# A change to a kernel

A Trainium2 kernel in Tile. Each change is traced through the code before it is run; then its result is given, and at the end why.

## The inputs

From the reference program:

~~~python
D_MODEL = 1024
BATCH = 1
SEQ = 512
DEPTH = 2
GRID_W = 64
CTX_LEN = 256
RET_HEADS = 4
RET_DK = 64
RET_DV = 128
RET_CHUNK = 128
RET_QK_W = RET_HEADS * RET_DK
RET_V_W = RET_HEADS * RET_DV
NA_HEADS = 8
NA_DH = 64
NA_KH = 8
NA_KW = 16
NA_W = NA_HEADS * NA_DH
MLA_HEADS = 8
MLA_Q_RANK = 256
MLA_KV_RANK = 256
MLA_NOPE = 64
MLA_ROPE = 32
MLA_DV = 64
MLA_V_W = MLA_HEADS * MLA_DV
D_FF = 4 * D_MODEL
ROPE_BASE = 10000.0
Q_BLOCK = 128
EPS = 1e-5
DEEPNORM_ALPHA = (2 * DEPTH) ** 0.25
DEEPNORM_BETA = (8 * DEPTH) ** -0.25
IN_SPLITS = (RET_QK_W, RET_QK_W, RET_V_W, RET_V_W, RET_V_W, NA_W, NA_W, NA_W,
             MLA_Q_RANK, MLA_KV_RANK, MLA_ROPE, D_MODEL, D_MODEL, D_MODEL)
IN_WIDTH = sum(IN_SPLITS)
kernel_name = 'hybrid_retention_natten_mla_dit_block'
_drawn_inputs = setup_inputs
def setup_inputs(seed: int = 0) -> dict:
    key = jax.random.key(seed)
    ks = jax.random.split(key, 24)
    f32 = jnp.float32
    L = DEPTH
    D = D_MODEL
    def nrm(k, shape, s):
        return s * jax.random.normal(k, shape, f32)
    base_decay = -(5.0 + jnp.arange(RET_HEADS, dtype=f32)) * float(np.log(2.0))
    return {
        'x': nrm(ks[0], (BATCH, SEQ, D), 1.0),
        'c': nrm(ks[1], (BATCH, D), 1.0),
        'ctx': nrm(ks[2], (BATCH, CTX_LEN, D), 1.0),
        'c_ctx': nrm(ks[3], (D,), 1.0),
        'w_ada': nrm(ks[4], (L, D, 6 * D), 0.5 * D ** -0.5),
        'b_ada': nrm(ks[5], (L, 6 * D), 0.01),
        'w_in': nrm(ks[6], (L, D, IN_WIDTH), D ** -0.5),
        'ret_log_decay': base_decay + nrm(ks[7], (L, 2, RET_HEADS), 0.1),
        'ret_gn_gain': 1.0 + nrm(ks[8], (L, RET_V_W), 0.02),
        'na_rpb': nrm(ks[9], (L, NA_HEADS, 2 * NA_KH - 1, 2 * NA_KW - 1), 0.1),
        'mla_q_norm': 1.0 + nrm(ks[10], (L, MLA_Q_RANK), 0.02),
        'mla_w_qup': nrm(ks[11], (L, MLA_Q_RANK, MLA_HEADS * (MLA_NOPE + MLA_ROPE)), MLA_Q_RANK ** -0.5),
        'mla_kv_norm': 1.0 + nrm(ks[12], (L, MLA_KV_RANK), 0.02),
        'mla_w_kvup': nrm(ks[13], (L, MLA_KV_RANK, MLA_HEADS * (MLA_NOPE + MLA_DV)), MLA_KV_RANK ** -0.5),
        'w_branch_ret': nrm(ks[14], (L, RET_V_W, D), DEEPNORM_BETA * RET_V_W ** -0.5),
        'w_branch_na': nrm(ks[15], (L, NA_W, D), DEEPNORM_BETA * NA_W ** -0.5),
        'w_branch_mla': nrm(ks[16], (L, MLA_V_W, D), DEEPNORM_BETA * MLA_V_W ** -0.5),
        'w_out': nrm(ks[17], (L, D, D), DEEPNORM_BETA * D ** -0.5),
        'w_ff1': nrm(ks[18], (L, D, D_FF), D ** -0.5),
        'w_ff2': nrm(ks[19], (L, D_FF, D), DEEPNORM_BETA * D_FF ** -0.5),
        'ln_gain': 1.0 + nrm(ks[20], (L, 2, D), 0.02),
        'ln_bias': nrm(ks[21], (L, 2, D), 0.01),
    }
def setup_inputs(seed=0):
    import zlib
    import numpy as np
    out = dict(_drawn_inputs(seed))
    spreads = {}
    factors = {'ctx': 5.032,
     'c_ctx': 4.182,
     'b_ada': 6.997,
     'ret_log_decay': 26.352,
     'ret_gn_gain': 8.0,
     'na_rpb': 64.0,
     'mla_q_norm': 8.0,
     'mla_w_qup': 8.0,
     'mla_kv_norm': 8.0,
     'mla_w_kvup': 5.608,
     'w_branch_na': 5.199,
     'w_branch_mla': 5.796,
     'ln_bias': 2.685}
    for name, (base, spread) in spreads.items():
        noise = np.random.default_rng([zlib.crc32(name.encode()), seed]).standard_normal(out[name].shape)
        drawn = base * np.exp(spread * noise) if base else spread * noise
        out[name] = jnp.asarray(drawn.astype(out[name].dtype))
    for name, factor in factors.items():
        out[name] = (out[name] * factor).astype(out[name].dtype)
    return out
~~~

## The kernel

This version passes the check below. Parts that the changes do not touch are left out, as marked.

~~~python
import math
from contextlib import ExitStack
import concourse.bass as bass
import concourse.tile as tile
from concourse import mybir
from concourse._compat import with_exitstack
F32 = mybir.dt.float32
F32R = mybir.dt.float32r
BF16 = mybir.dt.bfloat16
AF = mybir.ActivationFunctionType
ALU = mybir.AluOpType
AX = mybir.AxisListType.X
PSUM = bass.MemoryType.PSUM
DEPTH = 2
D = 1024
KT = D // 128
NX = 512
NZ = 256
GW = 64
EPS = 1e-5
ALPHA = (2 * DEPTH) ** 0.25
NEG = -1.0e30
MLA_SCALE = 96.0 ** -0.5
N_DBL = 30
N_SGL = 13
N_PT = 2
N_FT = 3
N_IDLE = 16
N_PIN = 38
OPEN_SPARE = True
OPEN_W = 1024
OPEN_ACT = True
N_W = 3
W_DVE = 512
PACE = (0.12, 0.2, 0.3, 0.4, 1.0, 0.05)
WANT = ((4.0, 2.0, 6.0, 8.0), (4.0, 2.0, 6.0, 8.0))
RET_LAGS = ((0, 1, 3), (0, 1, 3))
class Units:
    def __init__(self):
        self.index = {}
        self.blocks = []
    def add(self, key, block):
        self.index[key] = len(self.blocks)
        self.blocks.append(block)
OFF = {}
# ... lines 46 to 71 left out
    def fm(w):
        k = w.shape[0] // 128
        return w.reshape(k, 128, w.shape[1]).transpose(1, 0, 2).reshape(128, -1)
# ... lines 75 to 77 left out
        def put(key, block):
            out[idx[(l,) + key], :, : block.shape[1]] = block
# ... lines 80 to 114 left out
SP_BADA, SP_GN, SP_QN, SP_KN, SP_LNG, SP_LNB, SP_LD = 0, 48, 52, 54, 56, 72, 88
SP_N = 96
# ... lines 117 to 119 left out
    def col(v):
        return v.reshape(-1, 128).T
# ... lines 122 to 130 left out
NA_START = (0, 8, 24, 32)
# ... lines 132 to 144 left out
TAB_N = 9
def tables():
    import numpy as np
    def ang(rot):
        t = np.arange(NX)
        n = rot // 4
        inv = (np.float32(10000.0) ** (-2.0 * np.arange(n, dtype=np.float32) / np.float32(rot // 2))).astype(np.float32)
        row, col = (t // GW).astype(np.float32), (t % GW).astype(np.float32)
        a = np.concatenate([row[:, None] * inv, col[:, None] * inv], axis=-1).astype(np.float32)
        return np.cos(a).T.astype(np.float32), np.sin(a).T.astype(np.float32)
# ... lines 155 to 174 left out
class Fill:
    def __init__(self):
        self.urgent = []
        self.jobs = []
        self.credit = 0.0
        self.after = None
    def step(self):
        for queue in (self.urgent, self.jobs):
            while queue:
                c = next(queue[0], None)
                if c is not None:
                    if self.after:
                        self.after(c)
                    return c
                queue.pop(0)
        return None
    def feed(self, want):
        self.credit += want
        while self.credit > 0:
            c = self.step()
            if c is None:
                self.credit = 0.0
                return
            self.credit -= c
    def finish(self, gen):
        if gen in self.urgent:
            self.urgent.remove(gen)
        for _ in gen:
            pass
    def rest(self):
        while self.step() is not None:
            pass
class Pending:
    def __init__(self):
        self.queue = []
    def add(self, gen):
        self.queue.append(gen)
    def step(self):
        while self.queue:
            if next(self.queue[0], "end") != "end":
                return
            self.queue.pop(0)
    def rest(self):
        while self.queue:
            self.step()
def cost(columns):
    return columns / 2400.0
@with_exitstack
def block_kernel(ctx, tc, xT, zT, cond, wu, sp, bias, tab, out):
    nc = tc.nc
    IDX = unit_index()
    const = ctx.enter_context(tc.tile_pool(name="const", bufs=1))
    dbls = ctx.enter_context(tc.tile_pool(name="dbls", bufs=N_DBL))
    sgls = ctx.enter_context(tc.tile_pool(name="sgls", bufs=N_SGL))
    pts_ = ctx.enter_context(tc.tile_pool(name="pts", bufs=N_PT))
    fts = ctx.enter_context(tc.tile_pool(name="fts", bufs=N_FT))
    wraw = ctx.enter_context(tc.tile_pool(name="wraw", bufs=3))
    graw = ctx.enter_context(tc.tile_pool(name="graw", bufs=1))
    wsp = ctx.enter_context(tc.tile_pool(name="wsp", bufs=N_W))
    small = ctx.enter_context(tc.tile_pool(name="small", bufs=4))
    dram = ctx.enter_context(tc.tile_pool(name="dram", bufs=1, space=bass.MemoryType.DRAM))
    ps_d = ctx.enter_context(tc.tile_pool(name="ps_d", bufs=3, space=PSUM))
    ps_s = ctx.enter_context(tc.tile_pool(name="ps_s", bufs=1, space=PSUM))
    ps_t = ctx.enter_context(tc.tile_pool(name="ps_t", bufs=1, space=PSUM))
    ps_o = ctx.enter_context(tc.tile_pool(name="ps_o", bufs=1, space=PSUM))
    count = [0]
    def nm(s):
        count[0] += 1
        return f"{s}_{count[0]}"
    def dbl(s="d"):
        return dbls.tile([128, 1024], F32, tag="dbl", name=nm(s))
    def sgl(s="s"):
        return sgls.tile([128, 512], F32, tag="sgl", name=nm(s))
    def ft(s="f"):
        return fts.tile([128, 512], F32, tag="ft", name=nm(s))
    def bank_d():
        return ps_d.tile([128, 512], F32, tag="pd", name=nm("pd"))
    def bank_s():
        return ps_s.tile([128, 1024], F32, tag="pss", name=nm("pss"))
    def bank_t():
        return ps_t.tile([128, 1024], F32, tag="pst", name=nm("pst"))
    def bank_o():
        return ps_o.tile([128, 512], F32, tag="pso", name=nm("pso"))
    class Turns:
        def __init__(self, alloc):
            self.alloc, self.left = alloc, []
        def __call__(self):
            if not self.left:
                t = self.alloc()
                self.left = [t[:, :512], t[:, 512:]]
            return self.left.pop(0)
    def tiny(n=4):
        return small.tile([128, 8], F32, tag="tiny", bufs=12, name=nm("tiny"))[:, :n]
    def R(ap):
        return ap.bitcast(F32R)
    act, dve, pool, pe, sync = nc.scalar, nc.vector, nc.gpsimd, nc.tensor, nc.sync
    fill, pend = Fill(), Pending()
    def hi_of(dst, src, scale=1.0):
        act.activation(R(dst), src, AF.Copy, scale=scale)
    def lo_of(dst, src, hi, eng=None):
        (eng or dve).tensor_tensor(R(dst), src, hi, op=ALU.subtract)
    pins = [N_PIN]
    def fetch_in(dst, src):
        i = sync.dma_start(dst, src)
        if pins[0] > 0:
            pins[0] -= 1
            tc.keep_in_program_order(i)
    spt = []
    for l in range(DEPTH):
        t = const.tile([128, SP_N], F32, name=f"sp{l}")
        sync.dma_start(t, sp[l])
        spt.append(t)
    ctab = const.tile([128, 136], F32, name="ctab")
    sync.dma_start(ctab, tab[7, :, :136])
    ident = ctab[:, :128]
    half = const.tile([128, 4], F32, name="half")
    dve.memset(half, -0.5)
    ones = const.tile([128, 1], F32, name="ones")
    dve.memset(ones, 1.0 / D)
    def load(*key, spare=False):
        raw = dbl("wraw") if spare else wraw.tile([128, 1024], F32, tag="wraw", name=nm("wraw"))
        fetch_in(raw, wu[IDX[key]])
        return raw
    def weight(*key, own=False, spare=False, w_dve=W_DVE):
        raw = load(*key, spare=spare)
        if own:
            w = (dbl("w"), dbl("w"))
        else:
            t = wsp.tile([128, 2, 1024], F32, tag="wsp", name=nm("wsp"))
            w = (t[:, 0], t[:, 1])
        hi_of(w[0], raw)
        for eng, cols in ((dve, slice(0, w_dve)), (pool, slice(w_dve, 1024))):
            if cols.start < cols.stop:
                lo_of(w[1][:, cols], raw[:, cols], w[0][:, cols], eng)
        return w
    def weight_part(key, off, n):
        raw = sgl("wpr")[:, :n]
        fetch_in(raw, wu[IDX[key]][:, off : off + n])
        w = (dbl if n > 256 else sgl)("wp").rearrange("p (t n) -> p t n", t=2)
        w = (w[:, 0, :n], w[:, 1, :n])
        hi_of(w[0], raw)
        lo_of(w[1], raw, w[0])
        return w
    def mm3(ps, a, b, start, stop):
        pe.matmul(ps, R(a[0]), R(b[0]), start=start, stop=False)
        pe.matmul(ps, R(a[0]), R(b[1]), start=False, stop=False)
        pe.matmul(ps, R(a[1]), R(b[0]), start=False, stop=stop)
    def cut(pair, cols):
        return (pair[0][:, cols], pair[1][:, cols])
    def fm(ps, w, off, h, ks, nk):
        for k in ks:
            o = off + 128 * k
            mm3(ps, cut(w, slice(o, o + 128)), h[k], k == 0, k == nk - 1)
    def fm_groups(w, off, groups, nk):
        r = []
        for h, n in groups:
            p = bank_d()[:, :n]
            fm(p, w, off, h, range(nk), nk)
            r.append(p)
        return r
    mods = [const.tile([128, 48, 2], F32, name=f"mod{l}") for l in range(DEPTH)]
    MOD_ADJUST = ((0, 1), (1, 1), (0, 0.5 / ALPHA), (0, 1), (1, 1), (0, 1.0 / ALPHA))
    def conditioning():
        ts = [pts_.tile([128, 1536], F32, tag="pt", name=nm("cond")) for _ in range(2)]
        for i, t in enumerate(ts):
            c = t[:, :D]
            sync.dma_start(c, cond[i : i + 1, :].partition_broadcast(128))
            h = dbl("cth")
            act.activation(h, c, AF.Tanh, scale=0.5)
            dve.scalar_tensor_tensor(c, h, 1.0, c, ALU.add, ALU.mult)
        return [t[:, :D] for t in ts] + [ts[0][:, D:].bitcast(BF16)]
    def modulation(l, c, raw, cs, pinned=False, shared=()):
        for t in shared:
            h = dbl("prod")
            pool.tensor_tensor(h, raw, cs[t], op=ALU.mult)
            act.activation(h, h, AF.Copy, scale=0.5, accum_out=mods[l][:, c, t : t + 1])
            dve.tensor_scalar(mods[l][:, c, t : t + 1], mods[l][:, c, t : t + 1], spt[l][:, SP_BADA + c : SP_BADA + c + 1], 0.0, op0=ALU.add, op1=ALU.add)
        for t in [t for t in range(2) if t not in shared]:
# ... lines 353 to 359 left out
    class Paced:
        def __init__(self, gen):
            self.gen, self.credit = gen, 0.0
        def step(self, rate):
            self.credit += rate
            while self.credit >= 1.0:
                self.credit -= 1.0
                next(self.gen, None)
        def rest(self):
            for _ in self.gen:
                pass
    def modulations(units, cs):
        def fetch(u):
            t = graw.tile([128, 1024], F32, tag="graw", name=nm("graw"))
            sync.dma_start(t, wu[IDX[u[0], "ada", u[1]]])
            return t
# ... lines 376 to 378 left out
        for i, u in enumerate(units):
# ... lines 380 to 382 left out
            yield
    def mod(l, kind, f, tok):
        return mods[l][:, 8 * kind + f, tok : tok + 1]
    def halves(t, n):
        return [t[:, i * n : (i + 1) * n] for i in range(t.shape[-1] // n)]
    def new_operand(n, nk):
        if n == 512:
            return [tuple(halves(dbl("op"), 512)) for _ in range(nk)]
        if nk == 1:
            return [tuple(halves(sgl("op"), 256))]
        r = []
        for _ in range(nk // 2):
            a = halves(dbl("op"), 256)
            r += [(a[0], a[1]), (a[2], a[3])]
        return r
    def new_tiles(n, nk):
        r = []
        while len(r) < nk:
            r += halves(dbl("t"), n)
        return r[:nk]
    def split_into(pair, src, eng=None):
        hi_of(pair[0], src)
        lo_of(pair[1], src, pair[0], eng)
    def affine_split(pair, src, scale, shift, eng, by_act=False):
        t = sgl("mh")[:, : src.shape[-1]]
        if by_act:
            act.activation(t, src, AF.Identity, scale=scale, bias=shift)
        else:
            dve.tensor_scalar(t, src, scale, shift, op0=ALU.mult, op1=ALU.add)
        act.activation(R(pair[0]), src, AF.Identity, scale=scale, bias=shift)
        lo_of(pair[1], t, pair[0], eng)
    def transposed(src, nkt, ps):
        for k in range(nkt):
            pe.transpose(ps[:, 128 * k : 128 * k + 128], src[:, 128 * k : 128 * k + 128], ident)
        v = ps[:, : 128 * nkt].rearrange("p (k q) -> p k q", q=128)
        t = pts_.tile([128, 1536], F32, tag="pt", name=nm("pt"))[:, : 256 * nkt].rearrange("p (k q) -> p k q", q=256)
        for a in range(0, nkt, 4):
            n = min(4, nkt - a)
            hi_of(t[:, a : a + n, 0:128], v[:, a : a + n])
            lo_of(t[:, a : a + n, 128:256], v[:, a : a + n], t[:, a : a + n, 0:128])
        return [t[:, k] for k in range(nkt)]
    def soft(p, src, nmax, scale):
        s = tiny(2)
        act.activation(p, src, AF.Exp, bias=nmax, scale=scale, accum_out=s[:, 0:1])
        dve.reciprocal(s[:, 1:2], s[:, 0:1])
        dve.tensor_scalar(p, p, s[:, 1:2], 0.0, op0=ALU.mult, op1=ALU.add)
    def weighted(o, vts, pts):
        n = len(vts)
        for k in range(n):
            pe.matmul(o, R(vts[k]), R(pts[k]), start=k == 0, stop=k == n - 1)
    def gather_o(t, o, nblk):
        v = o[:, : 256 * nblk].rearrange("p (b q) -> p b q", q=256)
        tmp = sgl("go")[:, : 128 * nblk].rearrange("p (b q) -> p b q", q=128)
        act.activation(tmp, v[:, :, 128:256], AF.Copy)
        dve.tensor_tensor(t, v[:, :, 0:128], tmp, op=ALU.add)
    def fold(y, t, odd):
        a, b = (64, 0) if odd else (0, 64)
        n = t.shape[-1]
        s = sgl("fo")[:, :n]
        act.activation(s[a : a + 64], t[b : b + 64], AF.Copy)
        pool.tensor_tensor(y[a : a + 64], t[a : a + 64], s[a : a + 64], op=ALU.add)
    def v_tile(dst, ps, hd):
        n = ps.shape[-1] // hd
        v = ps.rearrange("p (h d) -> p h d", d=hd)
        d = dst[:, : 2 * hd * n].rearrange("p (h t d) -> p h t d", h=n, t=2)
        hi_of(d[:, :, 0], v)
        lo_of(d[:, :, 1], v, d[:, :, 0])
    def token_major(ps, lhs, ws, nk_unit, nk):
        for k in range(nk):
            w = ws[k // nk_unit]
            o = (k % nk_unit) * 256
            a = lhs(k)
            pe.matmul(ps, R(a[0]), R(w[0][:, o : o + 256]), start=k == 0, stop=False)
            pe.matmul(ps, R(a[1]), R(w[0][:, o : o + 256]), start=False, stop=False)
            pe.matmul(ps, R(a[0]), R(w[1][:, o : o + 256]), start=False, stop=k == nk - 1)
    def tok_tiles(h, n):
        def one(i):
            return lambda k: cut(h[k], slice(128 * i, 128 * i + 128))
        return [one(i) for i in range(n // 128)]
    def plain_item(get, pst, finish):
        st = {}
        def s0():
            scores, st["v"] = get()
            sps = st["s"]()
            for i in range(2):
                scores(sps[:, 256 * i : 256 * i + 256], i)
            m = tiny(2)
            dve.tensor_reduce(m, sps.rearrange("p (i n) -> p i n", i=2), AX, ALU.max, negate=True)
            p = st["p"] = sgl("p")
            for i in range(2):
                soft(p[:, 256 * i : 256 * i + 256], sps[:, 256 * i : 256 * i + 256], m[:, i : i + 1], 1.0)
        def s1():
            st["pt"] = transposed(st["p"], 4, pst())
        def s2():
            o = bank_o()
            for i in range(2):
                weighted(o[:, 256 * i : 256 * i + 256], st["v"], st["pt"][2 * i : 2 * i + 2])
            t = sgl("tz")[:, :256]
            gather_o(t.rearrange("p (b q) -> p b q", q=128), o, 2)
            finish(t)
        return st, (s0, s1, s2)
    def pipeline(items, lags, want, tick=None):
        n = len(items)
        for t in range(n + lags[-1]):
            for s, lag in enumerate(lags):
                if 0 <= t - lag < n:
                    items[t - lag][s]()
                fill.feed(want / len(lags))
            if tick:
                tick(t)
    def token_sums(cols):
        ps = bank_o()
        for terms, c in cols:
            for i, t in enumerate(terms):
                pe.matmul(ps[:, c : c + 1], t, ones, start=i == 0, stop=i == len(terms) - 1)
        return ps
    def spread(ps, o, vec, n):
        for i in range(n // 128):
            pe.transpose(ps[:, o + 128 * i : o + 128 * i + 128], vec[:, i : i + 1].broadcast_to([128, 128]), ident)
    class Normed:
        def __init__(self, l, gain, n, banks):
            self.g = [spt[l][:, gain + i : gain + i + 1] for i in range(2)]
            self.n = n
            self.raw = [sgl("pr")[:, :n] for _ in range(2)]
            self.sq = [sgl("sq")[:, :n] for _ in range(2)]
            for i in range(2):
                act.activation(self.raw[i], banks[i], AF.Copy)
                act.activation(self.sq[i], banks[i], AF.Square)
        def sums(self):
            nt = self.n // 128
            ss = token_sums([([q[:, 128 * i : 128 * i + 128] for q in self.sq], i) for i in range(nt)])
            self.rs = tiny(nt)
            dve.tensor_scalar(self.rs, ss[:, :nt], D / 256.0, EPS, op0=ALU.mult, op1=ALU.add)
            pool.tensor_tensor(self.rs, self.rs, half[:, 0:1].broadcast_to([128, nt]), op=ALU.pow)
        def result(self):
            ps = bank_d()[:, : self.n]
            spread(ps, 0, self.rs, self.n)
            o = new_operand(self.n, 2)
            for i in range(2):
                dve.scalar_tensor_tensor(self.raw[i], self.raw[i], self.g[i], ps, ALU.mult, ALU.mult)
                split_into(o[i], self.raw[i])
            return o
    def mla(l, hx, hz, need, qn, kn, res, want, ahead):
# ... lines 526 to 528 left out
        ys = [[dram.tile([128, n], F32, name=f"my{l}_{i}_{n}") for i in range(4)] for n in ((NX, NZ) if need else (NX,))]
        res.extend(ys)
        krd = [dram.tile([32, 1024], F32, name=f"kr{l}_{i}") for i in range(2)]
# ... lines 532 to 550 left out
        def prep_values(hg):
            vup = weight_part((l, "vup", hg), 0, 512)
            vs = new_tiles(512, 6)
            for i0 in range(0, 6, 2):
                ps = bank_d()
                for i in range(2):
                    p = ps[:, 256 * i : 256 * i + 256]
                    token_major(p, lhss[i0 + i], [vup], 2, 2)
                    v_tile(vs[i0 + i], p, 64)
                yield cost(12 * 256)
            state["v", hg] = vs
        def fetch_pair(pair):
            t = state["w", pair] = graw.tile([128, 1024], F32, tag="graw", name=nm("wpair"))
            fetch_in(t[:, :512], wu[IDX[l, "qup", pair // 2]][:, 512 * (pair % 2) : 512 * (pair % 2) + 512])
            fetch_in(t[:, 512:768], wu[IDX[l, "kup", 0]][:, 256 * pair : 256 * pair + 256])
        def split_weight(raw):
            w = sgl("wp")
            w = (w[:, :256], w[:, 256:])
            split_into(w, raw)
            return w
# ... lines 571 to 610 left out
        def scores(ps, q, k, i):
            a = [x[0:96, 128 * i : 128 * i + 128] for x in q]
            mm3(ps, a, [x[0:96] for x in k], True, True)
        jobs = {}
        def begin(head):
            for g in jobs.pop(head):
                fill.finish(g)
        def queue_next(head):
            if head == 7:
                ahead()
                return
            new = ([prep_keys((head + 1) // 2)] if head % 2 else []) + [prep_query(head + 1)]
            for g in new:
                next(g)
            jobs.setdefault(head + 1, []).extend(new)
            fill.urgent.extend(new)
        def done(head, g, t):
            odd = head % 2
            if not odd:
                state["y", g] = sgl("my")[:, : t.shape[-1]]
            y = state["y", g]
            fold(y, t, odd)
            if odd:
                sync.dma_start(ys[g][head // 2], y)
# ... lines 635 to 651 left out
            def s1():
                st["pt"] = transposed(st["p"], 6, bank_t())
            def s2():
                if i == 0:
                    state["tx"] = sgl("tx")
                if i % 2 == 0:
                    state["o"] = bank_o()
                o, tx = state["o"], state["tx"]
                vh = [v[:, 128 * (head % 4) : 128 * (head % 4) + 128] for v in state["v", head // 4]]
                weighted(o[:, 256 * (i % 2) : 256 * (i % 2) + 256], vh, st["pt"])
                if i % 2:
                    gather_o(tx[:, 128 * i - 128 : 128 * i + 128].rearrange("p (b q) -> p b q", q=128), o, 2)
                if i == 3:
                    done(head, 0, tx)
            return s0, s1, s2
        def z_item(head):
            def get():
                qz = state["q", head][1]
                kz = state["k", head // 2][1][head % 2]
                vh = [v[:, 128 * (head % 4) : 128 * (head % 4) + 128] for v in state["v", head // 4]]
                return (lambda ps, i: scores(ps, qz, kz, i)), vh[4:6]
            st, stages = plain_item(get, bank_t, lambda t: done(head, 1, t))
            st["s"] = lambda: bank_s()[:, :512]
            return stages
# ... lines 676 to 689 left out
        def tick(t):
            if t == len(items) // 2 + 1:
                for _ in prep_values(1):
                    pass
        pipeline(items, (0, 1, 2), want, tick)
    class Natten:
        def __init__(self, l, hx, hz, need, res):
            self.l, self.hx, self.hz, self.need = l, hx, hz, need
            self.ys = [[dram.tile([128, n], F32, name=f"ny{l}_{i}_{n}") for i in range(4)]
                       for n in ((NX, NZ) if need else (NX,))]
            res.extend(self.ys)
            self.state = {}
            self.jobs = {}
            self.bank = Turns(bank_s)
            self.bank_t = Turns(bank_t)
        def values(self, hg):
# ... lines 706 to 708 left out
            vd = dram.tile([NX, 512], F32, name=f"vd{l}_{hg}")
# ... lines 710 to 724 left out
            self.state["v", hg] = (vx, vz)
        def stacked(self, dst, src, scale, view, query):
            xs, low = dst
            for o, x in enumerate(xs):
                r, q = (slice(0, 64), slice(64, 128))[:: 1 - 2 * o]
                hi_of(view(x)[r], src[r], scale)
                lo = x[q] if query else low[r]
                dve.scalar_tensor_tensor(R(view(lo)), src[r], scale, view(x)[r], ALU.mult, ALU.subtract)
                if not query:
                    pool.tensor_copy(R(x[q]), x[r])
        def project(self, name, pair, scale, zneed):
            w = weight(self.l, name, pair)
            query = name == "nq"
# ... lines 738 to 748 left out
        def scores(self, ps, q, qcols, k, kcols, o):
            rows = slice(64 * o, 64 * o + 64)
            pe.matmul(ps, R(q[0][o][:, qcols]), R(k[0][o][:, kcols]), start=True, stop=False)
            pe.matmul(ps, R(q[0][o][rows, qcols]), R(k[1][rows, kcols]), start=False, stop=True)
        def pair_jobs(self, pair):
            return [self.project("nk", pair, 1.0, True), self.project("nq", pair, 0.125, self.need)]
        def start(self):
            t = graw.tile([128, 1024], F32, tag="graw", name=nm("zbias"))
            self.zbias = halves(t, 512)
            for t in self.zbias:
                dve.memset(t[:, 256:512], 0.0)
            self.jobs[0] = [self.values(0)] + self.pair_jobs(0)
            fill.urgent.extend(self.jobs[0])
        def begin(self, pair):
            for g in self.jobs.pop(pair):
                fill.finish(g)
        def load_bias(self, n):
            if n < 32:
                head, b = divmod(n, 4)
                i = sync.dma_start(self.zbias[n % 2][:, :256], bias[self.l, head, b // 2, :, 256 * (b % 2) : 256 * (b % 2) + 256])
                if n < 2:
                    tc.keep_in_program_order(i)
        def queue_next(self, pair, ahead):
            if pair == 3:
                ahead()
                return
            self.jobs[pair + 1] = self.pair_jobs(pair + 1) + ([self.values(1)] if pair == 1 else [])
            fill.urgent.extend(self.jobs[pair + 1])
# ... lines 777 to 802 left out
            def s1():
                st["pt"] = transposed(st["p"], 4, self.bank_t())
# ... lines 805 to 826 left out
        def z_item(self, pair, o):
# ... lines 828 to 830 left out
            def get():
                qz, kz, vz = state["nq", pair][1], state["nk", pair][1], state["v", pair // 2][1]
                def scores(ps, i):
                    self.scores(ps, qz, slice(128 * i, 128 * i + 128), kz, slice(0, 256), o)
                return scores, [vz[0][:, vc], vz[1][:, vc]]
            def finish(t):
                if o == 0:
                    state["yz"] = sgl("nyz")[:, :256]
                fold(state["yz"], t, o)
                if o:
                    sync.dma_start(self.ys[1][pair], state["yz"])
# ... lines 842 to 844 left out
        def run(self, want, ahead):
            items = []
            for head in range(8):
                items += [self.x_item(head // 2, head % 2, b, ahead) for b in range(4)]
                if self.need:
                    items.append(self.z_item(head // 2, head % 2))
            pipeline(items, (0, 2, 3), want)
    def ret_gates(l, hx, hz, need, store):
        tiles = (tok_tiles(hx, NX) + tok_tiles(hz, NZ))[: 6 if need else 4]
        for p2 in range(2):
            for i in range(len(tiles)):
                store[p2, i] = [dram.tile([128, 256], F32, name=f"gd{l}_{p2}_{i}_{dr}") for dr in range(2)]
# ... lines 857 to 867 left out
    class Retention:
        def __init__(self, l, hx, hz, need, gates, res):
            self.l, self.hx, self.hz, self.need, self.gates = l, hx, hz, need, gates
            self.ys = [[dram.tile([128, n], F32, name=f"ry{l}_{i}_{n}") for i in range(2)] + [None, None]
                       for n in ((NX, NZ) if need else (NX,))]
            res.extend(self.ys)
            S = spt[l]
            e, u, d, r = tiny(8), tiny(8), tiny(8), tiny(8)
            lg = self.lg = const.tile([128, 8], F32, name=f"lg{l}")
            act.activation(e, S[:, SP_LD : SP_LD + 8], AF.Exp)
            dve.tensor_scalar(u, e, -1.0, 1.0, op0=ALU.mult, op1=ALU.add)
            dve.tensor_scalar(d, u, -1.0, 1.0, op0=ALU.mult, op1=ALU.add)
            act.activation(u, u, AF.Ln)
            dve.tensor_scalar(r, d, 1e-30, 0.0, op0=ALU.max, op1=ALU.add)
            dve.reciprocal(r, r)
            dve.tensor_tensor(r, r, e, op=ALU.mult)
            dve.tensor_tensor(u, u, r, op=ALU.mult)
            dve.tensor_scalar(d, d, 0.0, -1.0, op0=ALU.is_equal, op1=ALU.mult)
            dve.tensor_tensor(d, d, e, op=ALU.mult)
            dve.tensor_tensor(lg, u, d, op=ALU.add)
            kd = self.kd = const.tile([128, 2, 4, 2], F32, name=f"kd{l}")
            cd = self.cd = const.tile([128, 4], F32, name=f"cd{l}")
            for i in range(2):
                for dr in range(2):
                    dve.tensor_scalar(kd[:, i, :, dr], lg[:, 4 * dr : 4 * dr + 4], ctab[:, 130 + 2 * dr + i : 131 + 2 * dr + i], 0.0, op0=ALU.mult, op1=ALU.add)
            act.activation(kd, kd, AF.Exp)
            for dr in range(2):
                rows = slice(64 * dr, 64 * dr + 64)
                act.activation(cd[rows], lg[rows, 4 * dr : 4 * dr + 4], AF.Exp, scale=256.0)
            self.state = {}
            self.bank = Turns(bank_s)
        def prep(self, p2):
# ... lines 900 to 905 left out
            sync.dma_start(sin, tab[1])
            def rotated(name, scale, zneed):
                w = weight(l, name, p2)
                ps = fm_groups(w, 0, [(hx, NX)] + ([(hz, NZ)] if zneed else []), KT)
# ... lines 910 to 1012 left out
        def item(self, p2, o, c):
# ... lines 1014 to 1038 left out
            def s1():
# ... lines 1040 to 1062 left out
                mv = small.tile([128, 4, 2], F32, tag="mv", name=nm("mv"))
                st6 = small.tile([128, 4, 6], F32, tag="st6", name=nm("st6"))
                rs = small.tile([128, 4], F32, tag="rs", name=nm("rs"))
# ... lines 1066 to 1075 left out
            def s2():
# ... lines 1077 to 1082 left out
                y = self.state["y"]
                dst = y[0][:, c0 : c0 + 256] if c < 2 else y[1]
                dve.tensor_scalar(dst, ps, spt[self.l][:, SP_GN + h : SP_GN + h + 1], 0.5, op0=ALU.mult, op1=ALU.mult)
                if c == (2 if self.need else 1):
                    for g in range(len(self.ys)):
                        if p2 == 0:
                            sync.dma_start(self.ys[g][h], y[g])
                        else:
                            self.ys[g][h] = y[g]
            return s0, s1, s2
        def run(self, p2, want, later):
            items = [self.item(p2, o, c) for o in range(2) for c in range(3 if self.need else 2)]
            pipeline(items, RET_LAGS[p2], want, lambda t: later.step(PACE[1]))
    def gate_tiles(l, groups, store):
        for b in range(3):
            for f in range(KT):
                store[b, f] = [dram.tile([128, n], F32, name=f"gg{l}_{b}_{f}_{n}") for _, n in groups]
        for b in (2, 1, 0):
            for f in range(KT):
                w = weight(l, f"g{b}", f)
                for g, (h, n) in enumerate(groups):
                    ps = bank_d()[:, :n]
                    fm(ps, w, 0, h, range(KT), KT)
                    t = ft("gate")[:, :n]
                    act.activation(t, ps, AF.Tanh, scale=0.5)
                    act.dma_start(store[b, f][g], t)
                    yield cost(24 * n)
    def branch_operands(sizes, y, held=()):
        ops = [new_operand(n, 4) for n in sizes]
        for k in range(4):
            for g, n in enumerate(sizes):
                t = y[g][k]
                if k not in held:
                    t = sgl("yb")[:, :n]
                    sync.dma_start(t, y[g][k])
                split_into(ops[g][k], t)
        return ops
    def branch(l, b, sizes, y, gates, total, final, ops=None):
        ops = ops or branch_operands(sizes, y)
        fresh = not total
        if fresh:
            total.extend(new_tiles(n, KT) for n in sizes)
        tiles = [(f, g, n) for f in range(KT) for g, n in enumerate(sizes)]
        def fetch(f, g, n):
            t = ft("gl")[:, :n]
            sync.dma_start(t, gates[b, f][g])
            return t
        ahead = fetch(*tiles[0])
        early = []
        for i, (f, g, n) in enumerate(tiles):
            if f % 2 == 0 and g == 0:
                w = weight(l, "br", b, f // 2)
                if final and f == 0:
                    bt = Turns(bank_t)
                    for ff, gg, nn in tiles[: 2 * len(sizes)]:
                        ps = (bank_d() if gg == 0 else bt())[:, :nn]
                        fm(ps, w, 512 * ff, ops[gg], range(3), 4)
                        early.append(ps)
            t = ahead
            if i + 1 < len(tiles):
                ahead = fetch(*tiles[i + 1])
            if early:
                ps = early.pop(0)
                fm(ps, w, 512 * (f % 2), ops[g], [3], 4)
            else:
# ... lines 1148 to 1152 left out
            else:
# ... lines 1154 to 1156 left out
                if final:
                    split_into(final[g][f], a, pool)
            yield cost(12 * n)
    class Stats:
        def __init__(self, n):
            self.n = n
            self.s, self.q = sgl("lns")[:, :n], sgl("lnq")[:, :n]
            self.first = None
        def add(self, f, u):
            if f == 0:
                act.activation(self.q, u, AF.Square)
                self.first = u
                return
            t = sgl("lnt")[:, : self.n]
            act.activation(t, u, AF.Square)
            dve.tensor_tensor(self.q, self.q, t, op=ALU.add)
            (pool if f % 2 else dve).tensor_tensor(self.s, self.first if f == 1 else self.s, u, op=ALU.add)
    def layer_norm(l, which, tok, us, st, dst, lm, kind, ready):
        n, nt = st.n, st.n // 128
        yield
        ss = token_sums([([st.s[:, 128 * i : 128 * i + 128]], i) for i in range(nt)]
                        + [([st.q[:, 128 * i : 128 * i + 128]], nt + i) for i in range(nt)])
        m, v = tiny(nt), tiny(nt)
        dve.tensor_copy(m, ss[:, :nt])
        dve.tensor_tensor(v, m, m, op=ALU.mult)
        dve.tensor_tensor(v, ss[:, nt : 2 * nt], v, op=ALU.subtract)
        dve.tensor_scalar(v, v, 0.0, EPS / ALPHA ** 2, op0=ALU.max, op1=ALU.add)
        pool.tensor_tensor(v, v, half[:, 0:1].broadcast_to([128, nt]), op=ALU.pow)
        S = spt[l]
        c = 8 * which
        gain, shift = S[:, SP_LNG + c : SP_LNG + c + 8], S[:, SP_LNB + c : SP_LNB + c + 8]
        if dst is not None:
            sc = mods[lm][:, 8 * kind + 8 : 8 * kind + 16, tok]
            sh = mods[lm][:, 8 * kind : 8 * kind + 8, tok]
            gain2, shift2 = tiny(8), tiny(8)
            dve.tensor_tensor(gain2, gain, sc, op=ALU.mult)
            dve.tensor_tensor(shift2, shift, sc, op=ALU.mult)
            dve.tensor_tensor(shift2, shift2, sh, op=ALU.add)
        yield
        ps = bank_s()
        spread(ps, 0, m, n)
        spread(ps, 512, v, n)
        mean, rstd = ps[:, :n], st.s
        act.activation(rstd, ps[:, 512 : 512 + n], AF.Copy)
        for f in range(KT):
            u = us[f]
            dve.tensor_tensor(u, u, mean, op=ALU.subtract)
            dve.tensor_tensor(u, u, rstd, op=ALU.mult)
            if dst is not None:
                affine_split(dst[f], u, gain2[:, f : f + 1], shift2[:, f : f + 1], pool)
            act.activation(u, u, AF.Identity, scale=gain[:, f : f + 1], bias=shift[:, f : f + 1])
            ready(f)
            if f % 2:
                yield
    NAMES = (("pkv", 0), ("pkv", 1), ("pq", 0), ("pq", 1))
    def first_weights(l, which, **kw):
        return [weight(l, *NAMES[i], own=i >= 2, **kw) for i in which]
    def outer(banks, ws, h, k):
        for ps, w in zip(banks, ws):
            fm(ps, w, 0, h, [k], KT)
    def normed_all(specs, want):
        ns = [Normed(*s) for s in specs]
        for x in ns:
            x.sums()
        fill.feed(want)
        r = []
        for x in ns:
            r.append(x.result())
        return r
    xd = [dram.tile([128, NX], F32, name=f"xd{f}") for f in range(KT)]
    def opening():
        idle = dbl("idle")
        dve.memset(idle, 0.0)
        ps = bank_o()
        for _ in range(N_IDLE):
            pe.matmul(ps, idle[:, :128], idle[:, :512], start=True, stop=True)
        hx, hz = new_operand(NX, KT), new_operand(NZ, KT)
        ws = []
        cs = conditioning()
        bt, bs = bank_t(), bank_s()
        bx = [bank_d(), bank_d(), bt[:, :512], bt[:, 512:]]
        bz = [bs[:, :256], bs[:, 512:768], bank_d()[:, :256]]
        def inputs(k):
            for kind in (1, 0):
                raw = dbl("ada")
                fetch_in(raw, wu[IDX[0, "ada", 8 * kind + k]])
                modulation(0, 8 * kind + k, raw, cs, shared=(1,) if kind == 0 else ())
            t, u = sgl("x0"), sgl("z0")[:, :NZ]
            fetch_in(t, xT[128 * k : 128 * k + 128, :])
            fetch_in(u, zT[128 * k : 128 * k + 128, :])
            return t, u
        tiles = inputs(0)
        for k in range(KT):
            if k in (0, 1):
                ws += first_weights(0, (2 * k, 2 * k + 1), spare=OPEN_SPARE, w_dve=OPEN_W)
            ahead = inputs(k + 1) if k + 1 < KT else None
            for h, t, tok in ((hx[k], tiles[0], 0), (hz[k], tiles[1], 1)):
                affine_split(h, t, mod(0, 1, k, tok), mod(0, 0, k, tok), pool, OPEN_ACT)
            tiles = ahead
            if k > 0:
# ... lines 1257 to 1263 left out
    for l in range(DEPTH):
        need = l < DEPTH - 1
# ... lines 1266 to 1283 left out
        y_ret, y_na, y_mla = [], [], []
        fill.jobs.append(ret_gates(l, hx, hz, need, g_ret))
        fill.jobs.append(gate_tiles(l, groups, g_mix))
        fill.feed(want[0])
        qn = [qx_.result()] + ([qz_.result()] if need else [])
# ... lines 1289 to 1291 left out
        preps = [ret.prep(0), ret.prep(1)]
        na.run(want[1], lambda: fill.urgent.append(preps[0]))
        fill.finish(preps[0])
        fill.urgent.append(preps[1])
        later = Paced(iter(()))
        if l == 0:
            later = Paced(modulations([(0, c) for c in range(16, 48)] + [(1, c) for c in range(48)], conditioning()))
            fill.after = lambda c: later.step(c * PACE[0])
        ret.run(0, want[2], later)
        fill.finish(preps[1])
        fill.rest()
        sizes = [n for _, n in groups]
        total = []
        fill.jobs.append(branch(l, 2, sizes, y_mla, g_mix, total, None))
        fill.jobs.append(branch(l, 1, sizes, y_na, g_mix, total, None))
        ret.run(1, want[3], later)
        fill.rest()
        ops = branch_operands(sizes, y_ret, (2, 3))
        yop = [new_operand(n, KT) for n in sizes]
# ... lines 1311 to 1313 left out
        else:
            bufs = [(0, NX)]
            rounds = [(0, slice(0, 256)), (0, slice(256, 512))]
        us = [new_tiles(n, KT) for _, n in bufs]
        for (tok, n), u in zip(bufs, us):
            for f in range(KT):
                sync.dma_start(u[f], ((zT if tok else xT)[128 * f : 128 * f + 128, :]) if l == 0 else xd[f])
        fill.after = None
        for c in branch(l, 0, sizes, y_ret, g_mix, total, yop, ops):
            later.step(c * PACE[5])
        if need:
            yop = yop[::-1]
        h2 = [new_operand(n, KT) for _, n in bufs]
        def nothing(f):
            pass
        for r, (b, cols) in enumerate(rounds):
            tok = bufs[b][0]
            n = cols.stop - cols.start
            yy = [cut(p, cols) for p in yop[b]]
            uu = [u[:, cols] for u in us[b]]
            st = Stats(n)
            def finish(f, ps):
                dve.scalar_tensor_tensor(uu[f], ps, mod(l, 2, f, tok), uu[f], ALU.mult, ALU.add)
                st.add(f, uu[f])
            f0 = 0
            if r == 0:
# ... lines 1340 to 1342 left out
                for f, (w, ps) in enumerate(early):
                    fm(ps, w, 0, yy, [KT - 1], KT)
                    finish(f, ps)
                f0 = 3
            for f in range(f0, KT):
                w = weight(l, "out", f)
                finish(f, fm_groups(w, 0, [(yy, n)], KT)[0])
                later.step(PACE[2])
                pend.step()
            pend.add(layer_norm(l, 0, tok, uu, st, [cut(p, cols) for p in h2[b]], l, 3, nothing))
        acc = [new_tiles(n, KT) for _, n in bufs]
        if need:
            hx, hz = None, None
            h_next = [None, None]
        for j in range(8):
            apart = j in (0, 7)
            for rnd in [[r] for r in rounds] if apart else [[(b, slice(0, n)) for b, (_, n) in enumerate(bufs)]]:
# ... lines 1360 to 1362 left out
                for i in range(4):
                    w = weight(l, "ff1", j, i)
                    for g, ps in enumerate(fm_groups(w, 0, hs, KT)):
# ... lines 1366 to 1368 left out
                        split_into(hid[g][i], t, pool)
                    later.step(PACE[4 if 1 <= j <= 6 else 3])
                    pend.step()
                last = j == 7
                stats = Stats(ns[0]) if last else None
                def evacuate(g, f, ps):
                    b, c = rnd[g]
                    tok = bufs[b][0]
                    a = acc[b][f][:, c]
                    if j == 0:
                        act.activation(a, ps, AF.Copy)
                    elif j < 7:
                        dve.tensor_tensor(a, ps, a, op=ALU.add)
                        if j == 6:
                            dve.scalar_tensor_tensor(a, a, mod(l, 5, f, tok), us[b][f][:, c], ALU.mult, ALU.add)
                    else:
                        dve.scalar_tensor_tensor(a, ps, mod(l, 5, f, tok), a, ALU.mult, ALU.add)
                        stats.add(f, a)
                for i in range(4):
                    w = weight(l, "ff2", j, i)
                    if i == 0:
                        bt = bank_t() if len(rnd) == 2 else None
                        banks = []
                        for jj in range(2):
                            for g, n in enumerate(ns):
                                ps = (bank_d() if g == len(ns) - 1 else bt[:, 512 * jj : 512 * jj + 512])[:, :n]
                                fm(ps, w, 512 * jj, hid[g], range(3), 4)
                                banks.append((g, jj, ps))
                        for g, jj, ps in banks:
                            fm(ps, w, 512 * jj, hid[g], [3], 4)
                            evacuate(g, jj, ps)
                    else:
                        for jj in range(2):
                            for g, n in enumerate(ns):
                                ps = bank_d()[:, :n]
                                fm(ps, w, 512 * jj, hid[g], range(4), 4)
                                evacuate(g, 2 * i + jj, ps)
                    later.step(PACE[4 if 1 <= j <= 6 else 3])
                    pend.step()
                if j == 6:
                    later.rest()
                if last:
                    b, cols = rnd[0]
                    tok, n = bufs[b][0], ns[0]
                    aa = [a[:, cols] for a in acc[b]]
                    if need:
                        h_next[tok] = new_operand(n, KT)
                        def ready(f, tok=tok, aa=aa):
                            if tok == 0:
                                sync.dma_start(xd[f], aa[f])
                    else:
                        def ready(f, cols=cols, aa=aa):
                            sync.dma_start(out[128 * f : 128 * f + 128, cols], aa[f])
                    ln = layer_norm(l, 1, tok, aa, stats, h_next[tok] if need else None, l + 1, 0, ready)
                    pend.add(ln)
        if need:
            hx, hz = h_next
            pend.step()
            ws = first_weights(l + 1, range(4))
            bz = [bank_d()[:, :NZ] for _ in range(2)]
            fm(bz[0], ws[0], 0, hz, range(KT), KT)
            pend.step()
            fm(bz[1], ws[1], 0, hz, range(KT), KT)
            kz_ = Normed(l + 1, SP_KN, NZ, bz)
            pend.rest()
            kz_.sums()
            bt = bank_t()
            bx = [bank_d(), bank_d(), bt[:, :512], bt[:, 512:]]
            for k in range(KT):
                outer(bx, ws, hx, k)
            kz_ = kz_.result()
            kx_ = Normed(l + 1, SP_KN, NX, bx[:2])
            kx_.sums()
            qx_ = Normed(l + 1, SP_QN, NX, bx[2:])
            qx_.sums()
            start = ([kx_.result(), kz_], qx_, None)
        else:
            pend.rest()
def kernel(**inputs):
    import numpy as np
    import concourse.bacc as bacc
    from concourse.bass_utils import run_bass_kernel_spmd
    inp = {k: np.ascontiguousarray(v) for k, v in inputs.items()}
    arrays = {
        "xT": np.ascontiguousarray(inp["x"][0].T),
        "zT": np.ascontiguousarray(inp["ctx"][0].T),
        "cond": np.stack([inp["c"][0], inp["c_ctx"]]),
        "wu": pack_weights(inp),
        "sp": pack_small(inp),
        "bias": pack_bias(inp["na_rpb"]),
        "tab": tables(),
    }
    nc = bacc.Bacc("TRN2", target_bir_lowering=False, num_devices=1)
    aps = {k: nc.dram_tensor(k, v.shape, mybir.dt.from_np(v.dtype), kind="ExternalInput").ap() for k, v in arrays.items()}
    o = nc.dram_tensor("outT", (D, NX), F32, kind="ExternalOutput").ap()
    with tile.TileContext(nc) as tc:
        block_kernel(tc, aps["xT"], aps["zT"], aps["cond"], aps["wu"], aps["sp"], aps["bias"], aps["tab"], o)
    r = run_bass_kernel_spmd(nc, [arrays], core_ids=[0])
    return np.ascontiguousarray(r.results[0]["outT"].T)[None]
~~~

## The check

Each version is built for the chip and then run in the instruction-level simulator with its race detector on. The run must end, and the outputs must be finite and agree with the reference within bounds. A version can fail by a data race, a semaphore race, a deadlock, NaN or inf, wrong values, a read of memory that it has not written, or a refusal by the build. The simulator fills memory that was never written with NaN and refuses most reads of bytes that still belong to an earlier tile. Tile gives a tile its slot at its first write; tiles of one tag take their slots in the order in which the code first writes them, while other ready work may be reordered; a deadlock over slots is found when the kernel is built. The race detector takes semaphore waits and drains, with what follows from them, as order. Queue order serves between TensorE's matmuls and transposes, except in the row-tile case below; on another engine it does not order a compute instruction's write after an earlier compute instruction's read, whatever the distance. It also counts as data races, when nothing orders them, two engines on one PSUM bank and 32-partition quadrant, reads included; two matmuls from different row tiles of one tiling mode into one bank and quadrant; and two Pool instructions in which different Q7 cores both read or both write the same 16 partitions, the cores being counted from each operand's start partition. A wait on an engine's compute instruction covers its earlier compute instructions. Most reads of SBUF or PSUM bytes last written under another tensor's name are refused, padding included.

## Change 1, to the kernel above

~~~diff
--- before.py
+++ after.py
@@ -1204,9 +1204,15 @@
             dve.tensor_tensor(u, u, rstd, op=ALU.mult)
             if dst is not None:
                 affine_split(dst[f], u, gain2[:, f : f + 1], shift2[:, f : f + 1], pool)
-            act.activation(u, u, AF.Identity, scale=gain[:, f : f + 1], bias=shift[:, f : f + 1])
-            ready(f)
+            if dst is None:
+                act.activation(u, u, AF.Identity, scale=gain[:, f : f + 1], bias=shift[:, f : f + 1])
+                ready(f)
             if f % 2:
+                yield
+        if dst is not None and ready:
+            for f in range(KT):
+                act.activation(us[f], us[f], AF.Identity, scale=gain[:, f : f + 1], bias=shift[:, f : f + 1])
+                ready(f)
                 yield
     NAMES = (("pkv", 0), ("pkv", 1), ("pq", 0), ("pq", 1))
     def first_weights(l, which, **kw):
@@ -1411,14 +1417,12 @@
                     b, cols = rnd[0]
                     tok, n = bufs[b][0], ns[0]
                     aa = [a[:, cols] for a in acc[b]]
+                    ready = None
                     if need:
                         h_next[tok] = new_operand(n, KT)
-                        def ready(f, tok=tok, aa=aa):
-                            if tok == 0:
-                                sync.dma_start(xd[f], aa[f])
-                    else:
+                    if tok == 0:
                         def ready(f, cols=cols, aa=aa):
-                            sync.dma_start(out[128 * f : 128 * f + 128, cols], aa[f])
+                            sync.dma_start(xd[f] if need else out[128 * f : 128 * f + 128, cols], aa[f])
                     ln = layer_norm(l, 1, tok, aa, stats, h_next[tok] if need else None, l + 1, 0, ready)
                     pend.add(ln)
         if need:
~~~

### Trace

1. The hunks in order.
 - Hunk 1a, inside the `f` loop of `layer_norm`: the final gain/shift activation on `u` and `ready(f)` now run there only when `dst is None`. Buffers: `us[f]` slices and, through `ready`, DRAM.
 - Hunk 1b, after that loop: with a `dst` and a truthy `ready`, a second loop does the eight activations and `ready(f)`, with a `yield` after each `f`. No new tile, tag or bank. The number of yields changes.
 - Hunk 2, caller at `j == 7`: `ready = None` by default. A function is defined only for `tok == 0`, sending to `xd[f]` or `out`. Indices `cols` and `aa` are bound as defaults.

2. Hunk 1a, legality and data. The moved line, `act.activation(us[f], us[f], AF.Identity, scale=gain[...], bias=shift[...])`, is an in-place ScalarE operation on SBUF with per-partition operands, as before. Does the deferral change what `affine_split` reads? It reads `u` after the `rstd` multiply and before the activation in both versions, so its input is unchanged. With `dst is None` (layer 1, `which` 1) the old order stands, and `ready` is defined because `bufs = [(0, NX)]` gives `tok == 0`. That path closes.

3. Hunk 2, the dropped z activation. In layer 0 with `tok == 1`, `ready` is `None`, so the z accumulators never get their last affine. Who would read them? Layer 1 has `us` loaded for x only, from `xd[f]`, and z continues only through `h_next`, which is `dst`. Nothing reads the missing value. `need` inside the closure is read late, but `pend.rest()` runs inside the same `l` iteration in both branches. `xd[f]` is [128, 512] and needs `aa[f]` of 512 columns. `h_next[tok] = new_operand(n, KT)` is made once per last round and must hold the whole of a buffer, so each layer-0 round covers its buffer entirely. This closes too.

4. Hunk 1b, the yields. Which calls take the second loop? The `which` 0 call passes `nothing`, a function and therefore truthy, with `dst` equal to the `h2` cuts. It takes the loop in both layers. Count the steps of such a generator:
 - step 1: bare first `yield`, nothing issued;
 - step 2: sums, `m`, `v`, `gain2`, `shift2`;
 - step 3: `spread`, `rstd`, `f` 0 and 1 into `dst`;
 - steps 4, 5, 6: `f` 2-3, 4-5, 6-7 into `dst`;
 - before the change, step 7 ended the generator;
 - now steps 7 to 14 are the eight deferred activations, and step 15 is the end.
`Pending.step` works only on `self.queue[0]`. It pops and moves to the next generator only when the head returns "end". So the second norm cannot begin before step 15 of the first.

5. Run the callers by hand in layer 0, `need` true. The lines defining `bufs` and `rounds` for `need` are left out. `yop = yop[::-1]` suggests z first, but step 3 gives one full round per buffer, and the count is the same in either order. Call them A and B.
 - Round r = 0: `f0 = 3`, five `pend.step()` calls with an empty queue. Then `pend.add(layer_norm(... A ...))`.
 - Round r = 1: `f` 0..7, eight `pend.step()` calls. Before: A ends on the seventh call and the queue is empty. Now: steps 1 to 6 write all of `h2[A]`, and steps 7 and 8 do the deferred `f` 0 and 1. Six deferred activations remain. Then B is added behind A.

6. FFN, `j = 0`. `apart` is true, so round A is taken alone, then round B. Round A makes four `pend.step()` calls after ff1 units and four after ff2 units, eight in all.
 - Before: all eight go to B. Steps 1 to 6 write every `h2[B]` pair, and step 7 ends it. Round B then reads finished operands.
 - Now: calls 1 to 6 issue A's deferred `f` 2..7. Call 7 finds A's end, pops it, and runs B's step 1, which issues nothing. Call 8 runs B's step 2, the statistics only.
Round A itself is sound: `h2[A]` was complete after r = 1.

7. Round B of `j = 0`, `i = 0`: is `h2[B]` written yet? `fm_groups(w, 0, hs, KT)` runs `fm` over `range(KT)`, so matmuls read both parts of all eight operand pairs. These come from `h2 = [new_operand(n, KT) for _, n in bufs]`, whose only writer is `affine_split(dst[f], ...)` in B's steps 3 to 6. B stands at step 2. The first `pend.step()` of this round comes only after those matmuls, and it would write `f` 0 and 1 alone.
Could left-out lines rescue it? Lines 1360 to 1362 are three lines before the loop, and `hs`, `ns` and `hid`, used below, have no other visible definition. Lines 1366 to 1368 come after `fm_groups` has already issued its matmuls for `i = 0`. The hidden content is not verified, but nothing printed advances `pend` between the eighth call and this read.

8. Can the scheduler repair the order? Dependencies follow the access order of the code. The matmul precedes the write, so the pair becomes a read followed by a later write, and the matmul has no producer. The tile has not had its first write, hence has no slot of its own with data in it. TensorE would read bytes never written under that tile's name, old `dbl` contents or fresh memory. The Trainium skill does not say what a tool does on such a read; the stated check refuses it.

9. Remaining places. Layer 1 has the same shape: two 256-column rounds, eight steps in r = 1, eight in round A of `j = 0`, so it has the same shortfall. The residual read of `us` at `j == 6` comes dozens of steps later and would be safe. In the tail of layer 0, a `pend.step()` falls between `first_weights` and the `bz` matmuls on `hz`. Round x of `j = 7` gives z's norm eight steps, and z with `ready` None has no extra yields, so that part holds, as does `pend.rest()` before `outer`.

10. Weighing: the in-place activation, the closures and the dropped z affine are harmless. The eight extra yields delay the second `which` 0 norm by eight steps, and the slack was two. The read of `h2[B]` before any write is fixed by trace order, so it is met on every schedule. Forecast: the version fails on a read of unwritten operand tiles in the first FFN block of layer 0. A builder that reports the slotless tile as a deadlock is the lesser possibility.

Verdict before the run: it reads memory that it has not written, or goes out of bounds (chance of passing: 4 in 100).

### Result

The version read memory that it had not written, or went out of bounds.

~~~text
RuntimeError: Attempt to read data for sbuf tensor op_1688_10109 (id: 1293) accessed memory that's potentially conflicting with
  - op_1605_9698 (line 245, id: 1225)
~~~

## Trying a fix

Step 7 found it. `op_1688_10109` is likely an `h2[B]` operand, read before its first write; its bytes were last `op_1605_9698`'s. Line 245 belongs to that older tile. The `yield` per deferred activation holds the queue's head, so a repair must restore the seven-call count.

~~~diff
--- before.py
+++ after.py
@@ -1214,5 +1214,4 @@
                 act.activation(us[f], us[f], AF.Identity, scale=gain[:, f : f + 1], bias=shift[:, f : f + 1])
                 ready(f)
-                yield
     NAMES = (("pkv", 0), ("pkv", 1), ("pq", 0), ("pq", 1))
     def first_weights(l, which, **kw):
~~~

The eight deferred activations now run in call 7, which also ends the norm and starts the next one, as before the change. `h2[B]` is then complete before its round in both layers. The deferral behind all operand writes stays, as does the dropped z affine. The deferred work writes in place and claims no tile, so a slot deadlock is unlikely. Left-out round and buffer lines, or a hidden fault in the changed tail, remain the risk. Chance of passing: 92 in 100.

The patched version passed the check.

The run confirms that ending these norms in seven calls removes the read; the patched version was not run on a chip. This is a cure. It gives up spreading the deferred activations over separate calls. "must restore the seven-call count" is too strong: the first norm could end as late as call 11 of the sixteen. "starts the next one" is false for them: none waits then. No run tested the closures or the dropped z affine alone.

## Why change 1 failed

The rule is the check's: most reads of SBUF or PSUM bytes last written under another tensor's name are refused, and the read of these matmul operands is one of them. Before the change the code wrote these operands before it read them, and Tile made its waits from that order: the second norm wrote its last operands on call 6 of the eight in the first round at `j == 0`.

A chip would be harmed too (not run): the code issues the matmuls before any write of those tiles, so they multiply stale bytes.

The trace in hindsight. The forecast was right. Steps 6 and 7 decided it.

Step 6 is false in "all eight go to B": the old generator takes seven calls, and the eighth meets an empty queue. Step 10 is false in "by eight steps": B's first step moves from call 1 to call 7 of the first `j = 0` round, six calls, because r = 1 absorbs two of the deferred activations.

Step 9's "Round x of `j = 7` gives z's norm eight steps" rests on z being first. The lines that define `rounds` are left out, but the passing kernel bears it out: its tail reads `hz` after a single `pend.step()` and before `pend.rest()`. The number is loose again: that norm ends on the seventh of the eight calls. Step 9 is false in "a `pend.step()` falls between `first_weights` and the `bz` matmuls": the first call comes before `first_weights`, and the second falls between the two `bz` products. The conclusion there does not depend on it. Step 7 leaned on unseen lines for `hs`. The result settles step 10's doubt between an unwritten read and a build deadlock.

To carry over. When yields are added to a generator served from the head of a first-in queue, recount the calls its callers make up to each fixed reader of its own output or of a later generator's. Here a slack of two calls could not absorb a delay of six.
